# A change to a kernel

A Trainium2 kernel in raw Bass. Each change is traced through the code before it is run; then its result is given, and at the end why.

## The inputs

From the reference program:

~~~python
D_MODEL = 1024
BATCH = 1
SEQ = 256
DEPTH = 1
POOL_GROUPS = 4
POOL_WINDOWS = (2, 4, 8, 16)
POOL_GROUP_W = 128
POOL_W = POOL_GROUPS * POOL_GROUP_W
POOL_OUT_GROUP_W = D_MODEL // POOL_GROUPS
ATTN_HEADS = 16
HEAD_DIM = 64
ATTN_W = ATTN_HEADS * HEAD_DIM
Q_BLOCK = 128
N_BRANCH = 2
IN_W = POOL_W + 3 * ATTN_W + ATTN_HEADS + N_BRANCH * D_MODEL
PEER_HEADS = 8
N_KEYS = 128
N_EXPERTS = N_KEYS * N_KEYS
PEER_HALF = 128
PEER_KEY_DIM = 2 * PEER_HALF
PEER_TOPK = 16
TOK_CHUNK = 128
N_MOD = 6
EPS = 1e-6
NEG_INF = -1e30
DEPTH_2 = 2
N_A_LAYERS = DEPTH_2 // 2
N_B_LAYERS = DEPTH_2 - N_A_LAYERS
D_FF = 2816
RWKV_HEAD = 64
RWKV_HEADS = D_MODEL // RWKV_HEAD
LORA_DECAY = 64
LORA_AAA = 64
LORA_GATE = 160
RWKV_LN_EPS = 64e-5
N_SHIFT_MIX = 6
DIFF_HEAD = 64
DIFF_HEADS = D_MODEL // (2 * DIFF_HEAD)
DIFF_V_HEAD = 2 * DIFF_HEAD
NORM_EPS = 1e-6
SUBLN_EPS = 1e-5
_drawn_inputs = setup_inputs
def setup_inputs(seed=0):
    out = dict(first_inputs(seed))
    for name, value in second_inputs(seed + 1).items():
        if name != "x":
            out[name + "_2"] = value
    return out
def setup_inputs(seed=0):
    import zlib
    import numpy as np
    out = dict(_drawn_inputs(seed))
    spreads = {}
    factors = {'norm1_g': 3.675,
     'pool_scale': 4.824,
     'norm2_g': 8.656,
     'ffn_norm_2': 3.25,
     'mix_norm_2': 4.357,
     'rwkv_w1_2': 7.176,
     'rwkv_w2_2': 6.918,
     'rwkv_a0_2': 4.648,
     'rwkv_k_k_2': 64.0,
     'rwkv_k_a_2': 8.0,
     'rwkv_ln_g_2': 64.0,
     'rwkv_ln_b_2': 64.0,
     'kv_norm_2': 44.414,
     'k_norm_2': 52.389,
     'diff_q_norm_2': 64.0,
     'diff_subln_2': 64.0,
     'diff_lambda_2': 3.587}
    for name, (base, spread) in spreads.items():
        noise = np.random.default_rng([zlib.crc32(name.encode()), seed]).standard_normal(out[name].shape)
        drawn = base * np.exp(spread * noise) if base else spread * noise
        out[name] = __import__('jax').numpy.asarray(drawn.astype(out[name].dtype))
    for name, factor in factors.items():
        out[name] = (out[name] * factor).astype(out[name].dtype)
    return out
~~~

## The kernel

This version passes the check below. Parts that the changes do not touch are left out, as marked.

~~~python
import math
from contextlib import ExitStack
import concourse.bass as bass
from concourse import mybir
F32 = mybir.dt.float32
F32R = mybir.dt.float32r
U32 = mybir.dt.uint32
I32 = mybir.dt.int32
ALU = mybir.AluOpType
ACT = mybir.ActivationFunctionType
AXX = mybir.AxisListType.X
P = 128
D = 1024
T = 256
KT = D // P
TT = T // P
# ... lines 17 to 22 left out
PEER_HEADS, TOPK, NKEYS = 8, 16, 128
# ... lines 24 to 34 left out
BASE, NSLOTS = {}, 0
# ... lines 36 to 56 left out
def build_program(nc, A, out):
    ctx = ExitStack()
    with ctx:
# ... lines 60 to 62 left out
        def S(name):
            if name not in sems:
                sems[name] = ctx.enter_context(nc.semaphore(name))
            return sems[name]
# ... lines 67 to 69 left out
        x = sb("x", [P, TT, D])
        hf = sb("hf", [P, KT, T])
# ... lines 72 to 76 left out
        aux = sb("aux", [P, 6400])
        ident = sb("ident", [P, P])
        ones = sb("ones", [P, T])
        amask = sb("amask", [P, 384])
# ... lines 81 to 89 left out
        bank = [ctx.enter_context(nc.psum_tensor(f"bank{i}", [P, 512], F32)) for i in range(8)]
        def bigs(i, count=1):
            return big[:, i * SLOTW:(i + count) * SLOTW]
        def fm(flat):
            return flat.rearrange("p (k t) -> p k t", t=T)
        def tm(flat):
            return flat.rearrange("p (a d) -> p a d", a=TT)
# ... lines 97 to 106 left out
        gt1, gt2 = aux[:, 0:D], aux[:, D:2 * D]
        h2tok = aux[:, 2 * D:4 * D].rearrange("p (a d) -> p a d", a=TT)
# ... lines 109 to 113 left out
        mod_bias = [aux[:, 2 * D + 512 * b:2 * D + 512 * (b + 1)] for b in range(3)]
        mod_rows = aux[:, 2 * D + 1536:2 * D + 2048]
        c_wide = aux[:, 5632:5632 + 32 * KT].rearrange("p (k c) -> p k c", k=KT)
# ... lines 117 to 127 left out
        logf, cumf, negf, ftmp = (aux[0:HEADS, 4096 + i * T:4096 + (i + 1) * T] for i in range(4))
# ... lines 129 to 133 left out
        att_stat = aux[:, 5120:5120 + 8 * 4].rearrange("p (b n) -> p b n", b=4)
# ... lines 135 to 222 left out
            def upto(self, n):
                while self.next <= min(n, NSLOTS - 1):
                    m = self.next
                    split_hi(self.act, m, m % WRING, 16 * (m // WRING + 1))
                    self.next += 1
# ... lines 228 to 230 left out
            def upto(self, n):
                while self.next <= min(n, NSLOTS - 1):
                    split_lo(self.dve, self.next, self.next % WRING)
                    self.next += 1
# ... lines 235 to 249 left out
        def project(pe, n, hi, lo, mode, ready=None):
# ... lines 251 to 283 left out
        part_ss = stat[:, 16:24].rearrange("p (a i) -> p a i", a=TT)
        def norm_parts(n):
            if n in (0, 2):
                parts = [[(tt, slice(0, D))] for tt in range(TT)]
            elif n in (1, 4, 8):
                parts = [[(tt, slice(j * CW, (j + 1) * CW)) for tt in range(TT)] for j in range(4)]
            else:
                parts = [[(tt, slice(half * 512, (half + 1) * 512))] for tt in range(TT) for half in range(2)]
            return [(XREADY.get(n, 0) - len(parts) + i + 1, p) for i, p in enumerate(parts)]
        def norm_squares(act, n):
            seen = [0] * TT
# ... lines 295 to 302 left out
        def norm_act(act, n, hi):
            if n > 0:
                norm_squares(act, n)
            if n in SPLIT:
                for kp in range(4):
                    act.wait_ge(S("norm_hf"), 4 * n + kp + 1)
                    act.activation(hh[:, 2 * kp:2 * kp + 2, :], hf[:, 2 * kp:2 * kp + 2, :], ACT.Copy)\
                       .then_inc(S("norm_hh"), 1)
        def norm_pool(pool, n):
            pieces = sum(len(p) for _, p in norm_parts(n)) // TT
# ... lines 313 to 323 left out
        def keep_warm(pe, products, b=2):
            for _ in range(products):
                pe.matmul(bank[b][:, 0:T], ident[:, :], ones[:, :], start=True, stop=True)
        def norm_turn(pe, n):
# ... lines 328 to 330 left out
            for kp in range(4):
                if n > 0:
                    pe.wait_ge(S("x_ready"), ready[kp][0] if len(ready[0][1]) > 1 else XREADY[n])
                for k in (2 * kp, 2 * kp + 1):
                    for tt in range(TT):
                        mm = pe.transpose(bank[4 + kp][:, (k % 2) * T + tt * P:(k % 2) * T + (tt + 1) * P],
                                          x[:, tt, k * P:(k + 1) * P], ident[:, :])
                mm.then_inc(S("norm_tr"), 1)
        def norm_spread(pe, n):
            pe.wait_ge(S("norm_rstd"), n + 1)
            for tt in range(TT):
                mm = pe.matmul(bank[3][:, tt * P:(tt + 1) * P], stat[:, 4 + tt:5 + tt].to_broadcast([P, P]), ident[:, :],
# ... lines 343 to 348 left out
        def norm_dve(dve, n, scale):
# ... lines 350 to 352 left out
            for kp in range(4):
                dve.wait_ge(S("norm_tr"), 4 * n + kp + 1)
                if scale is None:
                    dve.tensor_tensor(hf[:, 2 * kp:2 * kp + 2, :], bank[4 + kp][:, :].rearrange("p (a t) -> p a t", a=2),
# ... lines 357 to 359 left out
                for k in (2 * kp, 2 * kp + 1):
                    src = bank[4 + kp][:, (k % 2) * T:(k % 2 + 1) * T]
                    v = dve.scalar_tensor_tensor(out=hf[:, k, :], in0=src, scalar=scale(k), in1=norm_row,
# ... lines 363 to 366 left out
        def norm_modulate(dve, n):
            dve.wait_ge(S("mod_dve"), MOD_DVE[f"scale{n}"])
            for kp in range(4):
                dve.wait_ge(S("norm_scaled"), 4 * n + kp + 1)
                for k in (2 * kp, 2 * kp + 1):
                    v = dve.tensor_scalar(hf[:, k, :], hf[:, k, :], modc[:, 32 + KT * n + k:33 + KT * n + k],
                                          modc[:, 16 * n + k:16 * n + k + 1], ALU.mult, ALU.add)
                v.then_inc(S("norm_hf"), 1)
        def norm_split(dve, n):
            for half in range(2):
                dve.wait_ge(S("norm_hh"), 4 * SPLIT.index(n) + 2 * half + 2)
                k0 = 4 * half
                dve.tensor_tensor(hl[:, k0:k0 + 4, :], hf[:, k0:k0 + 4, :], hh[:, k0:k0 + 4, :].bitcast(F32),
# ... lines 380 to 394 left out
        def ffn_pe(pe, f):
# ... lines 396 to 420 left out
            def down(n, i, r, first, last):
# ... lines 422 to 425 left out
                for tt in range(TT):
                    for half in range(2):
                        for a in range(2):
                            rows = slice(a * T + tt * P, a * T + (tt + 1) * P)
                            for m, (ap, wp) in enumerate(((act_hi, wh), (act_lo, wh), (act_hi, wl))):
                                mm = pe.matmul(bank[4 + 2 * tt + half][:, :], ap[:, rows],
                                               wp[:, a, half * 512:(half + 1) * 512],
# ... lines 433 to 480 left out
        def ffn_dve(dve, f, lo):
# ... lines 482 to 517 left out
            for tt in range(TT):
                for half in range(2):
                    part = x[:, tt, half * 512:(half + 1) * 512]
                    dve.scalar_tensor_tensor(out=part, in0=bank[4 + 2 * tt + half][:, :], scalar=0.5, in1=part,
# ... lines 522 to 563 left out
        CONSTS = {"ones": 1, "ident": 2, "causal": 4, "token_count": 5}
        pool_order = []
        def setup_pool(pool):
            o = Order(pool, S("pool_order"))
            pool_order.append(o)
            o(pool.memset(ident[:, :], 0.0))
# ... lines 570 to 572 left out
            pool.affine_select(out=ident[:, :], in_=ident[:, :], compare_op=ALU.not_equal, fill=1.0, base=0,
                               pattern=[[-1, P]], channel_multiplier=1).then_inc(S("consts"), 1)
            o(pool.memset(amask[:, :], 0.0))
            o.wait()
            for c0 in (0, 256):
                pool.affine_select(out=amask[:, c0:c0 + P], in_=amask[:, c0:c0 + P], compare_op=ALU.is_ge, fill=NEG,
# ... lines 579 to 588 left out
        def mod_turn_pe(pe, b):
# ... lines 590 to 599 left out
            for j in range(4):
                mm = pe.transpose(to[:, j * P:(j + 1) * P], mod_rows[:, j * P:(j + 1) * P], ident[:, :])
            mm.then_inc(S("mod_turn"), 1)
        def setup_pe(pe):
            pe.wait_ge(S("consts"), CONSTS["ident"])
            pe.wait_ge(S("c_loaded"), 16)
            pe.transpose(bank[4][:, 0:KT], c_rows, ident[0:KT, 0:KT]).then_inc(S("setup_tr"), 1)
            pe.wait_ge(S("mod_dve"), MOD_DVE["c_wide"])
            for j in range(MOD_FRONT):
# ... lines 609 to 613 left out
                if j == 6:
                    pe.wait_ge(S("params"), N_PARAMS)
                    pe.transpose(bank[1][:, 0:P], vec_rows[:, 0:P], ident[:, :])
                    pe.transpose(bank[1][:, P:NVEC], vec_rows[0:NVEC_B, P:2 * P], ident[0:NVEC_B, 0:NVEC_B])\
# ... lines 618 to 665 left out
        def block1_pe(pe):
            pe.wait_ge(S("mod_dve"), MOD_DVE["sh1_sc1"])
            keep_warm(pe, 3)
            for n in range(WIN, WIN + 22):
# ... lines 670 to 674 left out
                if n == WIN + 1:
                    pe.wait_ge(S("late_params"), N_LATE)
                    for k in range(KT):
                        mm = pe.matmul(bank[2][0:HEADS, 0:T], w_f[:, k, :], hf[:, k, :], start=(k == 0),
# ... lines 679 to 682 left out
            for g in range(4):
                for half in range(2):
                    mm = pe.matmul(bank[4 + g][:, half * T:(half + 1) * T], w_pool[:, g, half * P:(half + 1) * P],
# ... lines 686 to 691 left out
            def scores(h):
# ... lines 693 to 695 left out
                for qt in range(TT):
# ... lines 697 to 705 left out
            def turn(h):
# ... lines 707 to 709 left out
                for j in range(3):
                    mm = pe.transpose(bank[4 + h % 2][:, j * P:(j + 1) * P], att_s[:, h % 4, j * P:(j + 1) * P],
                                      ident[:, :])
# ... lines 713 to 737 left out
        def forget_softplus(act):
# ... lines 739 to 746 left out
            act.activation(mask_r, amask[:, :], ACT.Copy).then_inc(S("att_consts"), 1)
            act.wait_ge(S("consts"), CONSTS["ident"])
            act.activation(ident_r, ident[:, :], ACT.Copy).then_inc(S("att_consts"), 1)
# ... lines 750 to 762 left out
        def block1_act(act, hi):
# ... lines 764 to 771 left out
            def exps(h):
# ... lines 773 to 775 left out
                for qt in range(TT):
# ... lines 777 to 785 left out
            def y1_hi(kp):
                act.wait_ge(S("att_out"), 2 * kp + 2)
                act.activation(hh[:, 2 * kp:2 * kp + 2, :], hf[:, 2 * kp:2 * kp + 2, :], ACT.Copy).then_inc(S("y1_hi"), 1)
# ... lines 789 to 825 left out
        def pooled_gate(dve):
            dve.wait_ge(S(f"proj_free{projection_number(GB0 - 1) % 2}"), projection_number(GB0 - 1) // 2 + 1)
            dve.wait_ge(S(f"proj_free{projection_number(GB0 - 2) % 2}"), projection_number(GB0 - 2) // 2 + 1)
            for g in range(4):
                dve.wait_ge(S("pool_out"), g + 1)
                for half in range(2):
                    k = 2 * g + half
                    v = dve.scalar_tensor_tensor(out=ga[:, k, :], in0=bank[4 + g][:, half * T:(half + 1) * T],
# ... lines 834 to 836 left out
        def block1_dve(dve, lo, o):
# ... lines 838 to 854 left out
            def row_max(h):
# ... lines 856 to 858 left out
                for qt in range(TT):
                    v = dve.tensor_reduce(att_stat[:, h % 4, qt:qt + 1], bank[2 + h % 2][:, P * qt:P * qt + P * (qt + 1)],
                                          AXX, ALU.max, negate=True)
                v.then_inc(S("att_max"), 1)
            def normalise(h):
                dve.wait_ge(S("att_exp"), h + 1)
                o(dve.reciprocal(att_stat[:, h % 4, 4:6], att_stat[:, h % 4, 2:4]))
                o.wait()
                for qt in range(TT):
                    s = att_s[:, h % 4, P * qt:P * qt + P * (qt + 1)]
                    v = dve.tensor_scalar(s, s, att_stat[:, h % 4, 4 + qt:5 + qt], None, ALU.mult)
                v.then_inc(S("att_p"), 1)
            def gate(k):
                dve.wait_ge(S("att_pv"), 2 * k + 2)
                dve.tensor_tensor(hf[:, k, :], bank[6 + k % 2][:, 0:T], gb[:, k, :], ALU.mult).then_inc(S("att_gated"), 1)
                dve.wait_ge(S("att_gated"), k + 1)
                dve.tensor_tensor(hf[:, k, :], hf[:, k, :], ga[:, k, :], ALU.add).then_inc(S("att_out"), 1)
            for h in range(HEADS + 6):
                if h < HEADS:
                    row_max(h)
                if 1 <= h <= HEADS:
                    normalise(h - 1)
                if h >= 7 and h % 2 == 1:
                    gate((h - 7) // 2)
            split_rest(dve, hf, "y1_hi", 0)
            residual(dve, lo, BASE["w_out"], gt1)
        def pool_windows(dve, o):
            win = big[:, 7 * SLOTW:8 * SLOTW].rearrange("p (b g t) -> p b g t", b=2, g=4)
            src = upool
            for b, free in ((projection_number(U0) % 2, projection_number(U0) // 2 + 1),
                            (projection_number(U0 + 1) % 2, projection_number(U0 + 1) // 2 + 1)):
                dve.wait_ge(S(f"proj_free{b}"), free)
            for level in range(4):
                shift, dst = 1 << level, win[:, level % 2, :, :]
                o(dve.tensor_tensor(dst[:, level:4, shift:T], src[:, level:4, shift:T], src[:, level:4, 0:T - shift],
                                    ALU.add))
                o(dve.tensor_copy(dst[:, level:4, 0:shift], src[:, level:4, 0:shift]))
                o.wait()
                src = dst
            for g, w in enumerate(POOL_WINDOWS):
                s = win[:, g % 2, g, :]
                dve.scalar_tensor_tensor(out=pooled[:, g, 16:T], in0=s[:, 16:T], scalar=1.0 / w, in1=upool[:, g, 16:T],
                                         op0=ALU.mult, op1=ALU.subtract)
                o(dve.tensor_tensor(s[:, 0:16], s[:, 0:16], inv_count[:, g, :], ALU.mult))
            o.wait()
            for g in range(4):
                dve.tensor_tensor(pooled[:, g, 0:16], win[:, g % 2, g, 0:16], upool[:, g, 0:16], ALU.subtract)\
                   .then_inc(S("pooled"), 1)
        res_count = [0]
        def split_rest(dve, values, hi_name, hi_before):
            for half in range(2):
                k = slice(4 * half, 4 * half + 4)
                dve.wait_ge(S(hi_name), hi_before + 2 * half + 2)
                dve.tensor_tensor(hl[:, k, :], values[:, k, :], hh[:, k, :].bitcast(F32), ALU.subtract)\
                   .then_inc(S("act_split"), 1)
        def residual(dve, lo, base, gate_bc=None):
            tmp = big[:, 0:2 * 512].rearrange("p (b a c) -> p b a c", b=2, a=TT)
            for j in range(4):
                lo.upto(base + j + 2)
                b, free = evac_ready(dve, base + j)
                two = b[:, :].rearrange("p (a t) -> p a t", a=TT)
                part = x[:, :, j * CW:(j + 1) * CW]
                if gate_bc is not None:
                    dve.tensor_tensor(tmp[:, j % 2], two, gate_bc[:, j * CW:(j + 1) * CW].unsqueeze(1)
                                      .to_broadcast([P, TT, CW]), ALU.mult).then_inc(free, 1)
                    dve.wait_ge(free, projection_number(base + j) // 2 + 1)
                    dve.tensor_tensor(part, part, tmp[:, j % 2], ALU.add).then_inc(S("x_ready"), 1)
                else:
                    dve.tensor_tensor(part, part, two, ALU.add).then_inc(free, 1)
                    dve.wait_ge(free, projection_number(base + j) // 2 + 1)
                    dve.sem_inc(S("x_ready"), 1)
        QRY = BASE["query"]
        UNITS, NROW = TT * PEER_HEADS, TT * PEER_HEADS * TOPK
        GROUP, LAG = 8, 12
        STEPS = NROW + LAG
        ring_rows = [big[:, s * D:(s + 1) * D] for s in range(RROWS)]
        keys_rows = big[:, 4 * SLOTW:5 * SLOTW].rearrange("p (j c) -> p j c", c=P)
        keysT = big[:, 6 * SLOTW:7 * SLOTW].rearrange("p (j n) -> p j n", n=NKEYS)
        scores_tok = big[:, 4 * SLOTW:6 * SLOTW].rearrange("p (a n) -> p a n", a=TT)
        query = big[:, 7 * SLOTW:7 * SLOTW + 1024].rearrange("p (b i t) -> p b i t", b=2, i=2)
        diag = big[:, 7 * SLOTW + 1024:8 * SLOTW].rearrange("p (s n) -> p s n", n=P)
        v_out = big[:, 6 * SLOTW:7 * SLOTW].rearrange("p (a d) -> p a d", a=TT)
        final_gain = big[:, 5 * SLOTW:5 * SLOTW + D]
        pair_grid = hf[:, 0:2, :].rearrange("p b (i j) -> p b i j", j=TOPK)
        half_s = aux[:, 4096:4608].rearrange("p (u i k) -> p u i k", u=UNITS, i=2)
        half_i = aux[:, 4608:5120].bitcast(U32).rearrange("p (u i k) -> p u i k", u=UNITS, i=2)
        half_if = aux[:, 5120:5632].rearrange("p (u i k) -> p u i k", u=UNITS, i=2)
        sel = aux[:, 5632:5888].bitcast(U32)
        top_s = aux[:, 5888:6144]
        expert = aux[:, 6144:6400].bitcast(I32)
        sel_part = aux[:, 0:32].bitcast(U32).rearrange("p (i k) -> p i k", i=2)
        sel_rank = aux[:, 32:64].rearrange("p (i k) -> p i k", i=2)
        sel_key = aux[:, 64:96].rearrange("p (i k) -> p i k", i=2)
        gates = aux[:, 512:768]
        dots = aux[:, 768:1024]
        gate_sum = small[:, 112:128]
        def u_turn(r):
            return r + max(0, r - LAG)
        def v_turn(r):
            return min(r + LAG + 1, NROW) + r
        def row_landed(eng, turn):
            eng.wait_ge(S(f"row{turn % RROWS}"), 16 * (turn // RROWS + 1))
        def row_consumed(eng, turn):
            eng.wait_ge(S(f"row_used{turn % RROWS}"), turn // RROWS + 1)
        def unit_columns(u):
            return slice(u * TOPK, (u + 1) * TOPK)
        EARLY_HEADS = 4
        V0_DONE = P + LAG
        def keys_pe(pe):
            pe.wait_ge(S("keys"), 16)
            for g in range(4):
                for j in range(4):
                    mm = pe.transpose(bank[4 + g][:, j * P:(j + 1) * P], keys_rows[:, 4 * g + j, :], ident[:, :])
                mm.then_inc(S("keys_tr"), 1)
# ... lines 973 to 987 stand in the diff
                    pe.wait_ge(S("key_scores_read"), h - 1)
                for tt in range(TT):
                    for i in range(2):
                        c = (tt * 2 + i) * P
                        mm = pe.matmul(bank[2 + h % 2][:, c:c + P], query[:, h % 2, i, tt * P:(tt + 1) * P],
                                       keysT[:, 2 * h + i, :], start=True, stop=True)
# ... lines 994 to 1010 stand in the diff
                    row_landed(pe, turn)
                    pe.wait_ge(S("diag"), r + 1)
                    for half in range(2):
                        mm = pe.matmul(bank[4 + 2 * tt + half][:, :], diag[:, turn % RROWS, :],
                                       ring_rows[turn % RROWS][:, half * 512:(half + 1) * 512],
                                       start=(r % P == 0), stop=True, skip_group_check=True)
                    mm.then_inc(S(f"row_used{turn % RROWS}"), 1)
        def keys_act(act):
            for g in range(4):
                act.wait_ge(S("keys_tr"), g + 1)
# ... lines 1021 to 1027 stand in the diff
                       .then_inc(S("h2tok"), 1)
            def query_out(h):
                b, free = evac_ready(act, QRY + h)
                if h >= 2:
                    act.wait_ge(S("key_scores"), h - 1)
                act.activation(query[:, h % 2], b[:, :], ACT.Copy).then_inc(S("query"), 1)
                act.wait_ge(S("query"), h + 1)
                act.sem_inc(free, 1)
            def key_scores_out(h):
                act.wait_ge(S("key_scores"), h + 1)
                act.activation(scores_tok[:, :, h * 256:(h + 1) * 256], bank[2 + h % 2][:, :], ACT.Copy)\
                   .then_inc(S("key_scores_read"), 1)
            def gate_exp(u):
                act.wait_ge(S("gate_shifted"), u + 1)
                act.activation(gates[:, unit_columns(u)], gates[:, unit_columns(u)], ACT.Exp,
                               accum_out=gate_sum[:, u:u + 1]).then_inc(S("gate_exp"), 1)
            def final_squares(tt):
                act.wait_ge(S("peer_x"), tt + 1)
                act.activation(v_out[:, tt, :], x[:, tt, :], ACT.Square, accum_out=stat[:, 8 + tt:9 + tt])\
                   .then_inc(S("final_ss"), 1)
# ... lines 1048 to 1055 stand in the diff
                    if at == 4:
# ... lines 1057 to 1064 stand in the diff
                    gate_exp(unit + 1)
                if i % GROUP == 0 and 0 < i <= NROW:
                    g = i // GROUP - 1
                    row_consumed(act, u_turn(i - 1))
                    act.activation(dots[:, g * GROUP:(g + 1) * GROUP], dots[:, g * GROUP:(g + 1) * GROUP], ACT.Gelu)\
                       .then_inc(S("gelu"), 1)
                r = i - (LAG - 2)
                if 0 <= r < NROW:
                    turn = v_turn(r)
                    act.wait_ge(S("v_coef"), r // GROUP + 1)
                    if turn >= RROWS:
                        row_consumed(act, turn - RROWS)
                    act.activation(diag[:, turn % RROWS, :], ident[:, :], ACT.Copy, scale=dots[:, r:r + 1])\
                       .then_inc(S("diag"), 1)
                if i == V0_DONE + 10:
                    final_squares(0)
                if i == NROW - 20:
                    act.wait_ge(S("experts"), UNITS)
                    act.dma_start(final_gain, A["final_g"].partition_broadcast(P)).then_inc(S("final_gain"), 16)
            final_squares(1)
        def peer_pool(pool):
            norm_pool(pool, 1)
            def gather(table, r, turn):
                if turn >= RROWS:
                    row_consumed(pool, turn - RROWS)
                pool.indirect_dma_start(ring_rows[turn % RROWS], None, table,
                                        bass.IndirectOffsetOnAxis(ap=expert[:, r:r + 1], axis=0))\
                    .then_inc(S(f"row{turn % RROWS}"), 16)
            def final_rstd(tt):
                pool.wait_ge(S("final_ss"), tt + 1)
                pool.tensor_scalar(stat[:, 10 + tt:11 + tt], stat[:, 8 + tt:9 + tt], 1.0 / D, EPS, ALU.mult, ALU.add)\
                    .then_inc(S("final_ms"), 1)
                pool.wait_ge(S("final_ms"), tt + 1)
                pool.tensor_tensor(stat[:, 12 + tt:13 + tt], stat[:, 10 + tt:11 + tt], stat[:, 6:7], ALU.pow)\
                    .then_inc(S("final_rstd"), 1)
            for i in range(STEPS):
                if i < NROW:
                    if i % TOPK == 0:
                        pool.wait_ge(S("experts"), i // TOPK + 1)
                    gather(A["peer_u"][0], i, u_turn(i))
                if i >= LAG:
                    gather(A["peer_v"][0], i - LAG, v_turn(i - LAG))
                if i == V0_DONE + 20:
                    final_rstd(0)
            final_rstd(1)
        def top16(dve, o, values, tops, indices):
            n = range(len(values))
            for b in range(2):
                part = slice(8 * b, 8 * b + 8)
                for i in n:
                    o(dve.max(tops[i][:, part], values[i]))
                    yield
                o.wait()
                for i in n:
                    o(dve.max_index(indices[i][:, part], tops[i][:, part], values[i]))
                    yield
                o.wait()
                if b == 0:
                    for i in n:
                        o(dve.match_replace(values[i], tops[i][:, part], values[i], -3e38))
                        yield
                    o.wait()
        def rank_experts(dve, o, u):
            tt, h = divmod(u, PEER_HEADS)
            cols = unit_columns(u)
            grid, hot = pair_grid[:, 0], pair_grid[:, 1]
            flat_grid = grid.rearrange("p i j -> p (i j)")
            dve.wait_ge(S("key_scores_read"), h + 1)
            yield from top16(dve, o, [scores_tok[:, tt, (2 * h + i) * NKEYS:(2 * h + i + 1) * NKEYS] for i in range(2)],
                             [half_s[:, u, i, :] for i in range(2)], [half_i[:, u, i, :] for i in range(2)])
            o(dve.tensor_tensor(grid, half_s[:, u, 0, :].unsqueeze(2).to_broadcast([P, TOPK, TOPK]),
                                half_s[:, u, 1, :].unsqueeze(1).to_broadcast([P, TOPK, TOPK]), ALU.add))
            yield
            o(dve.tensor_copy(half_if[:, u], half_i[:, u]))
            yield
            o.wait()
            yield from top16(dve, o, [flat_grid], [top_s[:, cols]], [sel[:, cols]])
            o(dve.tensor_scalar(sel_part[:, 0], sel[:, cols], 4, None, ALU.logical_shift_right))
            o(dve.tensor_scalar(sel_part[:, 1], sel[:, cols], 15, None, ALU.bitwise_and))
            yield
            o.wait()
            o(dve.tensor_scalar(sel_rank[:, :, :], sel_part[:, :, :], 1.0, None, ALU.add))
            yield
            o.wait()
            rank = small[:, 80:96].unsqueeze(1).to_broadcast([P, TOPK, TOPK])
            for i in range(2):
                o(dve.tensor_tensor(hot, sel_rank[:, i].unsqueeze(2).to_broadcast([P, TOPK, TOPK]), rank, ALU.is_equal))
                yield
                o.wait()
                o(dve.tensor_tensor(hot, hot, half_if[:, u, i, :].unsqueeze(1).to_broadcast([P, TOPK, TOPK]), ALU.mult))
                yield
                o.wait()
                o(dve.tensor_reduce(sel_key[:, i], hot, AXX, ALU.add))
                yield
                o.wait()
            dve.scalar_tensor_tensor(out=expert[:, cols], in0=sel_key[:, 0], scalar=float(NKEYS), in1=sel_key[:, 1],
                                     op0=ALU.mult, op1=ALU.add).then_inc(S("experts"), 1)
            yield
            dve.tensor_tensor(gates[:, cols], top_s[:, cols],
                              top_s[:, u * TOPK:u * TOPK + 1].to_broadcast([P, TOPK]), ALU.subtract)\
               .then_inc(S("gate_shifted"), 1)
        def peer_dve(dve, lo, o):
            norm_dve(dve, 1, None)
            def dot_product(r):
                turn = u_turn(r)
                row = ring_rows[turn % RROWS]
                row_landed(dve, turn)
                dve.scalar_tensor_tensor(out=row, in0=row, scalar=1.0, in1=h2tok[:, r // P, :], op0=ALU.mult, op1=ALU.mult,
                                         accum_out=dots[:, r:r + 1]).then_inc(S(f"row_used{turn % RROWS}"), 1)
            def gate_inverse(u):
                dve.wait_ge(S("gate_exp"), u + 1)
                o(dve.reciprocal(gate_sum[:, u:u + 1], gate_sum[:, u:u + 1]))
                o.wait()
            def coefficients(g):
                c, u = slice(g * GROUP, (g + 1) * GROUP), g * GROUP // TOPK
                dve.wait_ge(S("gelu"), g + 1)
                dve.scalar_tensor_tensor(out=dots[:, c], in0=dots[:, c], scalar=gate_sum[:, u:u + 1], in1=gates[:, c],
                                         op0=ALU.mult, op1=ALU.mult).then_inc(S("v_coef"), 1)
            def add_experts(tt):
                row_consumed(dve, v_turn(tt * P + P - 1))
                for half in range(2):
                    part = slice(half * 512, (half + 1) * 512)
                    o(dve.tensor_tensor(v_out[:, tt, part], bank[4 + 2 * tt + half][:, :], gt2[:, part], ALU.mult))
                o.wait()
                dve.tensor_tensor(x[:, tt, :], x[:, tt, :], v_out[:, tt, :], ALU.add).then_inc(S("peer_x"), 1)
            def fold_masks():
                dve.wait_ge(S("masks"), 1)
                o(dve.tensor_copy(wkv_masks[DH:P, :, 0:DH], wkv_masks[DH:P, :, DH:P]))
                o.wait()
                for half in (slice(0, DH), slice(DH, P)):
                    o(dve.tensor_copy(wkv_masks[half, 0, DH:P], ident[half, half]))
                o.wait()
            def final_scale(tt):
                dve.wait_ge(S("final_rstd"), tt + 1)
# ... lines 1199 to 1210 stand in the diff
                if at == 4 and unit < PEER_HEADS - EARLY_HEADS:
                    lo.upto(QRY + unit + EARLY_HEADS + 2)
                if i < NROW:
                    dot_product(i)
                if at == 6 and unit < UNITS:
                    gate_inverse(unit)
                if i % GROUP == 1 and GROUP < i <= NROW + 1:
                    coefficients(i // GROUP - 1)
                if at == 10 and unit + 2 < UNITS:
                    ranking = rank_experts(dve, o, unit + 2)
                for _ in range(3):
                    next(ranking, None)
                if i == V0_DONE + 4:
                    add_experts(0)
                if i == NROW - 6:
                    final_scale(0)
                if i == V0_DONE + 20:
                    fold_masks()
            add_experts(1)
            final_scale(1)
        RKV = BASE["rkv"]
        dx, gate_fm = fm(bigs(0)), fm(bigs(0))
        mixed = [fm(bigs(1)), fm(bigs(2))]
        rT, kkT, keyT, vT, sig, aT = fm(bigs(3)), fm(bigs(1)), fm(bigs(4)), fm(bigs(5)), fm(bigs(6)), fm(bigs(7))
        scratch, kk_squares, growth = fm(bigs(2)), fm(aux[:, 0:SLOTW]), fm(aux[:, 2 * SLOTW:3 * SLOTW])
        lw1 = aux[:, 0:512].rearrange("p (k c) -> p k c", k=KT)
        la1 = aux[:, 512:1024].rearrange("p (k c) -> p k c", k=KT)
        lg1 = aux[:, 1024:2304].rearrange("p (k c) -> p k c", k=KT)
        lw2, la2 = aux[0:LORA, 2304:3328], aux[LORA:2 * LORA, 2304:3328]
        lg2 = [aux[:, 3328:4352], aux[0:LORA_G - P, 4352:5376]]
        mid_w, mid_a = amask[0:LORA, 0:T], amask[LORA:2 * LORA, 0:T]
        mid_g = [big[:, 5 * SLOTW:5 * SLOTW + T], big[0:LORA_G - P, 5 * SLOTW + T:5 * SLOTW + 2 * T]]
        CHUNK, CHUNKS = 64, T // 64
        chunk_mid = small[:, 0:KT * CHUNKS]
        carry = small[:, 32:32 + (CHUNKS - 1) * KT]
        y_stat, y_mean = small[:, 144:176], small[:, 176:208]
        one_minus_ka = small[:, 248:256]
        flat = "p k t -> p (k t)"
        tok_bk = bigs(6).rearrange("p (b w c) -> p b w c", b=2, w=2)
        v_tok = w_raw[(RKV + 12) % WRING][:, :].rearrange("p (c n) -> p c n", c=CHUNKS)
        y_tok = hf[:, :, :].rearrange(flat)
        def head_groups(tile2048):
            return tile2048.rearrange("p (g c) -> p g c", c=DH)
        kept = aux[:, 0:12 * 512].rearrange("p (b m n) -> p b m n", b=2, m=6)
        spare = bigs(2).rearrange("p (m n) -> p m n", m=4)
        chain_flat = w_raw[(RKV + 13) % WRING][:, :].rearrange("p (m n) -> p m n", m=4)
        state = chain_flat[:, 3]
        def group(flat512, g):
            return flat512[:, g * T:(g + 1) * T]
        def wkv_matrices(c, g):
            t_inv, n_1, n_2, key_mix, key_out, beta_out = (group(kept[:, c % 2, m], g) for m in range(6))
            return dict(T=t_inv, N1=n_1, N2=n_2, K=key_mix, RK=key_out, RB=beta_out, D=group(spare[:, 0], g),
                        Dt=group(spare[:, 1], g), D2=group(spare[:, 2], g), D2t=group(spare[:, 3], g),
                        N=group(spare[:, 0], g), E=group(chain_flat[:, 0], g), x=group(chain_flat[:, 1], g),
                        u=group(chain_flat[:, 2], g), S=group(state, g))
        PREP, CHAIN = 7, 5
        WKV = [("prep", 0, i) for i in range(PREP)]
        for _c in range(CHUNKS):
            for _i in range(PREP):
                if _c + 1 < CHUNKS:
                    WKV.append(("prep", _c + 1, _i))
                if _i < CHAIN:
                    WKV.append(("chain", _c, _i))
        WKV_DVE = [(w, c, i) for w, c, i in WKV
                   if (w == "prep" and i < 6) or (w == "chain" and (i in (2, 3) or (i == 4 and c < CHUNKS - 1)))]
        WKV_ACT = [(w, c, i) for w, c, i in WKV
                   if (w == "prep" and i > 0 and not (i == 4 and c == CHUNKS - 1)) or (w == "chain" and i in (0, 1, 4))]
        def wkv_count(steps, step, g):
            return 2 * steps.index(step) + g + 1
        def wkv_last(steps, step, g):
            earlier = [s for s in WKV[:WKV.index(step)] if s[0] == step[0] and s in steps]
            return wkv_count(steps, earlier[-1], g) if earlier else 0
        def masks_pool(pool):
            o = pool_order[0]
            for m in (*raw_masks, head_pick[:, :, :], half_ones[:, :],
                      head_rows[:, :]):
                o(pool.memset(m, 1.0))
            o.wait()
            def keep(m, pattern, base, mult, op):
                o(pool.affine_select(out=m, in_=m, compare_op=op, fill=0.0, base=base, pattern=pattern,
# ... lines 1291 to 1318 left out
        head_rstd = aux[0:HEADS // 2, SLOTW:SLOTW + 2 * T]
        def head_sums_pe(pe, i, squares):
            pe.wait_ge(S("head_squares"), 4 * (i + 1))
            for k in range(KT):
                half, i = k // 4, k % 4
                mm = pe.matmul(bank[4][0:HEADS // 2, half * T:(half + 1) * T], head_pick[:, i, :], squares[:, k, :],
# ... lines 1325 to 1349 left out
        def rwkv_pe(pe):
# ... lines 1351 to 1404 left out
            for c in range(CHUNKS):
                for k in range(KT):
                    for g in range(2):
                        ch = slice(g * DH, (g + 1) * DH)
                        mm = pe.matmul(bank[c][ch, k * DH:(k + 1) * DH], vT[ch, k, c * CHUNK:(c + 1) * CHUNK],
                                       ident[ch, ch], start=True, stop=True)
# ... lines 1411 to 1418 left out
            for kp in range(4):
                for k in (2 * kp, 2 * kp + 1):
                    for c in range(CHUNKS):
                        for g in range(2):
                            ch, col0 = slice(g * DH, (g + 1) * DH), (k % 2) * T + c * CHUNK
                            mm = pe.matmul(bank[4 + kp][ch, col0:col0 + CHUNK],
                                           y_tok[ch, c * 512 + k * DH:c * 512 + (k + 1) * DH], ident[ch, ch],
# ... lines 1426 to 1430 left out
        def wkv_pe(pe):
            for step in WKV:
                what, c, i = step
                tok = slice(c * CHUNK, (c + 1) * CHUNK)
                for g in range(2):
# ... lines 1436 to 1445 left out
                    def tiles(name):
# ... lines 1447 to 1454 left out
                        if name == "I":
                            return lambda ch, j: ident[ch, ch]
                        return lambda ch, j: m[name][ch, j * DH:(j + 1) * DH]
                    def product(to, side, *terms):
                        for j in range(4):
                            for t, (lhs, rhs) in enumerate(terms):
                                for half in range(2):
                                    ch = slice(half * DH, (half + 1) * DH)
# ... lines 1463 to 1562 left out
                        v = dve.tensor_tensor(heads(m["S"]), heads(chain_dve[:, T:2 * T]), after, ALU.mult)
                    v.then_inc(S("wkv_dve"), 1)
        def rwkv_act(act, hi):
# ... lines 1566 to 1621 left out
            act.activation(growth, hf[:, :, :], ACT.Exp, scale=DECAY).then_inc(S("decays"), 1)
            act.wait_ge(S("decays"), 1)
            act.activation(carry, carry, ACT.Exp, scale=-DECAY)
            act.activation(hf[:, :, :], hf[:, :, :], ACT.Exp, scale=-DECAY).then_inc(S("decays"), 1)
# ... lines 1626 to 1651 left out
        def rwkv_dve(dve, lo, o):
            norm_dve(dve, 3, lambda k: col("mix0", k))
            dve.wait_ge(S("norm_hf"), 16)
            o(dve.tensor_scalar(dx[:, :, 0:1], hf[:, :, 0:1], -1.0, None, ALU.mult))
            o(dve.tensor_tensor(dx[:, :, 1:T], hf[:, :, 0:T - 1], hf[:, :, 1:T], ALU.subtract))
            o.wait()
            def mix(position, m):
                for k in range(KT):
                    v = dve.scalar_tensor_tensor(out=mixed[(position - 1) % 2][:, k, :], in0=dx[:, k, :],
                                                 scalar=col(f"mu{m}", k), in1=hf[:, k, :], op0=ALU.mult, op1=ALU.add)
# ... lines 1662 to 1685 left out
            sums = hf[:, :, :].rearrange(flat)
# ... lines 1687 to 1689 left out
            for j in range(KT * TT):
# ... lines 1691 to 1738 left out
            dve.tensor_tensor(rT, rT, hf[:, :, :], ALU.mult).then_inc(S("wkv_in"), 1)
# ... lines 1740 to 1803 left out
        def kv_dve(dve, lo, o):
            norm_dve(dve, 5, lambda k: col("kv_norm", k))
            for j in range(8):
                lo.upto(KV + j + 2)
                if j >= 4:
                    b, free = evac_ready(dve, KV + j)
                    dve.tensor_copy(v_sh[:, :, (j - 4) * CW:(j - 3) * CW], b[:, :].rearrange("p (a c) -> p a c", a=TT))\
# ... lines 1811 to 1818 left out
        df_junk = big[:, 5 * SLOTW + 512:5 * SLOTW + 512 + 2 * 2 * P].rearrange("p (b a n) -> p b a n", b=2, a=TT)
# ... lines 1820 to 1825 left out
        lam_rows = aux[0:1, 0:4 * DH].rearrange("p (a b c) -> p a b c", a=2, b=2)
        lam_products = aux[0:1, 256:256 + 2 * DH].rearrange("p (a c) -> p a c", a=2)
        lam_exp, lam_row = aux[0:1, 384:386], aux[0:1, 386:387]
        distances = amask[:, :]
        def key_span(qt):
            return slice(P * qt, P * qt + P * (qt + 1))
        def distance_pool(pool):
            pool.wait_ge(S("x_ready"), XREADY[4])
            o = pool_order[0]
            for qt in range(TT):
# ... lines 1836 to 1844 left out
        def diff_pe(pe):
# ... lines 1846 to 1854 left out
            def scores(h):
                for c in range(2):
# ... lines 1857 to 1859 left out
                    for qt in range(TT):
# ... lines 1861 to 1863 left out
            def turn(h):
# ... lines 1865 to 1867 left out
                for j in range(3):
                    mm = pe.transpose(bank[4 + h % 2][:, j * P:(j + 1) * P], df_s[:, h % 3, 0, j * P:(j + 1) * P],
                                      ident[:, :])
# ... lines 1871 to 1887 left out
            for kp in range(4):
                for k in (2 * kp, 2 * kp + 1):
                    for tt in range(TT):
                        mm = pe.transpose(bank[4 + kp][:, (k % 2) * T + tt * P:(k % 2) * T + (tt + 1) * P],
                                          o_tok[:, tt, k * P:(k + 1) * P], ident[:, :])
# ... lines 1893 to 1895 left out
        def diff_act(act, hi):
# ... lines 1897 to 1906 left out
            def exps(h):
                for c in range(2):
                    act.wait_ge(S("df_max"), 2 * h + c + 1)
                    for qt in range(TT):
# ... lines 1911 to 1919 left out
            def outputs(h):
# ... lines 1921 to 1923 left out
                for qt in range(TT):
# ... lines 1925 to 1938 left out
            for kp in range(4):
                act.wait_ge(S("mix_scaled"), kp + 5)
                act.activation(hh[:, 2 * kp:2 * kp + 2, :], hf[:, 2 * kp:2 * kp + 2, :], ACT.Copy).then_inc(S("mix_out_hi"), 1)
            hi.upto(BASE["diff_o"] + 5)
        def diff_dve(dve, lo, o):
# ... lines 1944 to 1962 left out
            def mask_max(h):
# ... lines 1964 to 1970 left out
                for c in range(2):
                    dve.wait_ge(S("df_masked"), 2 * h + c + 1)
                    for qt in range(TT):
# ... lines 1974 to 1976 left out
            def combine(h):
# ... lines 1978 to 1985 left out
                for qt in range(TT):
# ... lines 1987 to 2001 left out
            dve.tensor_tensor(o3, o3, o_ss.unsqueeze(2).to_broadcast([P, TT * DIFF_HEADS, 2 * DH]), ALU.mult)\
               .then_inc(S("mix_normed"), 1)
            for kp in range(4):
                dve.wait_ge(S("mix_turned"), kp + 5)
                dve.tensor_scalar(hf[:, 2 * kp:2 * kp + 2, :], bank[4 + kp][:, :].rearrange("p (a t) -> p a t", a=2),
                                  subln_gain, None, ALU.mult).then_inc(S("mix_scaled"), 1)
            split_rest(dve, hf, "mix_out_hi", 4)
# ... lines 2009 to 2097 left out
~~~

## The check

Each version is built for the chip and then run in the instruction-level simulator with its race detector on. The run must end, and the outputs must be finite and agree with the reference within bounds. A version can fail by a data race, a semaphore race, a deadlock, NaN or inf, wrong values, a read of memory that it has not written, or a refusal by the build. The simulator fills memory that was never written with NaN and refuses most reads of bytes that still belong to an earlier tile.

## Change 1, to the kernel above

~~~diff
--- before.py
+++ after.py
@@ -973,15 +973,14 @@
         def peer_pe(pe):
             pe.wait_ge(S("keysT"), 4)
             norm_pe(pe, 1)
-            def turn_h2():
+            def turn_h2(tt):
                 pe.wait_ge(S("norm_hf"), 8)
-                for tt in range(TT):
-                    for half in range(2):
-                        for j in range(4):
-                            k = 4 * half + j
-                            mm = pe.transpose(bank[4 + 2 * tt + half][:, j * P:(j + 1) * P],
-                                              hf[:, k, tt * P:(tt + 1) * P], ident[:, :])
-                        mm.then_inc(S("h2tok_tr"), 1)
+                for half in range(2):
+                    for j in range(4):
+                        k = 4 * half + j
+                        mm = pe.transpose(bank[4 + 2 * tt + half][:, j * P:(j + 1) * P],
+                                          hf[:, k, tt * P:(tt + 1) * P], ident[:, :])
+                    mm.then_inc(S("h2tok_tr"), 1)
             def key_scores(h):
                 pe.wait_ge(S("query"), h + 1)
                 if h >= 2:
@@ -994,17 +993,16 @@
                 mm.then_inc(S("key_scores"), 1)
             for h in range(EARLY_HEADS):
                 project(pe, QRY + h, hh, hl, "F", fresh_norm(pe, 1) if h == 0 else None)
-                if h == 0:
-                    turn_h2()
-                if h >= 1:
-                    key_scores(h - 1)
+                if h < 2:
+                    turn_h2(h)
+                key_scores(h)
             pe.wait_ge(S("h2tok"), 4)
             for i in range(STEPS):
                 unit, at = divmod(i, TOPK)
                 if at == 4 and unit < PEER_HEADS - EARLY_HEADS:
                     project(pe, QRY + unit + EARLY_HEADS, hh, hl, "F")
-                if at == 9 and unit <= PEER_HEADS - EARLY_HEADS:
-                    key_scores(unit + EARLY_HEADS - 1)
+                if at == 9 and unit < PEER_HEADS - EARLY_HEADS:
+                    key_scores(unit + EARLY_HEADS)
                 if i >= LAG:
                     r = i - LAG
                     turn, tt = v_turn(r), r // P
@@ -1021,7 +1019,7 @@
                 act.activation(keysT[:, 4 * g:4 * g + 4, :], bank[4 + g][:, :], ACT.Copy).then_inc(S("keysT"), 1)
         def peer_act(act, hi):
             norm_act(act, 1, hi)
-            for tt in range(TT):
+            def h2_out(tt):
                 for half in range(2):
                     act.wait_ge(S("h2tok_tr"), 2 * tt + half + 1)
                     act.activation(h2tok[:, tt, half * 512:(half + 1) * 512], bank[4 + 2 * tt + half][:, :], ACT.Copy)\
@@ -1048,8 +1046,9 @@
             for h in range(EARLY_HEADS):
                 hi.upto(QRY + h + 2)
                 query_out(h)
-                if h >= 1:
-                    key_scores_out(h - 1)
+                key_scores_out(h)
+                if h < 2:
+                    h2_out(h)
             for i in range(STEPS):
                 unit, at = divmod(i, TOPK)
                 if unit < PEER_HEADS - EARLY_HEADS:
@@ -1057,8 +1056,8 @@
                         hi.upto(QRY + unit + EARLY_HEADS + 2)
                     if at == 6:
                         query_out(unit + EARLY_HEADS)
-                if at == 11 and unit <= PEER_HEADS - EARLY_HEADS:
-                    key_scores_out(unit + EARLY_HEADS - 1)
+                if at == 11 and unit < PEER_HEADS - EARLY_HEADS:
+                    key_scores_out(unit + EARLY_HEADS)
                 if i in (0, 2):
                     gate_exp(i // 2)
                 elif at == 8 and 1 <= unit < UNITS - 1:
@@ -1199,12 +1198,12 @@
                 dve.wait_ge(S("final_gain"), 16)
                 dve.scalar_tensor_tensor(out=x[:, tt, :], in0=x[:, tt, :], scalar=stat[:, 12 + tt:13 + tt], in1=final_gain,
                                          op0=ALU.mult, op1=ALU.mult).then_inc(S("x_ready"), 1)
-            lo.upto(QRY + 3)
-            dve.wait_ge(S("h2tok"), 4)
+            lo.upto(QRY + 2)
             for u in range(2):
-                lo.upto(QRY + u + 4)
                 for _ in rank_experts(dve, o, u):
                     pass
+                lo.upto(QRY + u + 4)
+            dve.wait_ge(S("h2tok"), 4)
             ranking = iter(())
             for i in range(STEPS):
                 unit, at = divmod(i, TOPK)
~~~

### Trace

1. The hunks, in order.
 - `turn_h2` (PE) becomes `turn_h2(tt)`: per call, two banks (4+2tt, 5+2tt), eight transposes out of `hf[:, k, tt*P:(tt+1)*P]`, two increments of `h2tok_tr`.
 - PE early loop: `turn_h2(0)` after projection 0, `turn_h2(1)` after projection 1, then `key_scores(h)` in the same iteration as projection h. In the STEPS loop, `key_scores(unit + EARLY_HEADS)` for unit < 4.
 - ACT: the `h2tok` copy loop becomes `h2_out(tt)`.
 - ACT early loop: `query_out(h)`, `key_scores_out(h)`, then `h2_out(h)` for h < 2.
 - ACT STEPS loop: `key_scores_out(unit + EARLY_HEADS)` at 11, unit < 4.
 - DVE: `lo.upto(QRY + 2)` first, then `rank_experts(0)` and `(1)`, each followed by `lo.upto(QRY + u + 4)`. `dve.wait_ge(S("h2tok"), 4)` moves from before the rankings to after them.

2. Counts of `h2tok_tr` and `h2tok`. PE gives 1, 2 in `turn_h2(0)` and 3, 4 in `turn_h2(1)`. `h2_out(0)` waits for 1, 2 and `h2_out(1)` for 3, 4. The order matches, `h2tok` reaches 4, and PE still waits for `h2tok` 4 before the V products overwrite banks 4 to 7. Consistent.

3. Can PE and ACT block each other in the early loop?
 - h=0: PE runs projection 0 and `turn_h2(0)`, then waits for `query` 1. ACT `query_out(0)` needs only projection 0. PE then issues `key_scores(0)`; ACT `key_scores_out(0)` waits for `key_scores` 1, then `h2_out(0)` finds `h2tok_tr` at 2.
 - h=1: the same shape with `query` 2, `key_scores` 2, `h2tok_tr` 4.
 - h=2: ACT `query_out(2)` waits for `key_scores` 1, PE `key_scores(2)` waits for `key_scores_read` 1; both were met at h=0.
 - h=3: each waits for 2; met.
 No cycle appears here.

4. The STEPS loop. Heads run 4 to 7 at units 0 to 3: project at 4, `query_out` at 6, `key_scores` at 9, `key_scores_out` at 11. Previously unit 0 at 9 did head 3 and unit 4 did head 7; now head 3 is done early, so eight heads are scored in both versions. The ranking of unit u=2 starts at unit 0 and needs `key_scores_read` 3, met early. u=6 starts at unit 4 and needs 7; head 6 is copied at unit 2. u=7 needs 8; head 7 is copied at unit 3. u=8 has h=0. All are met.

5. The weight halves. Does DVE feed projections 1 to 3 in time? `lo.upto(QRY + 2)` covers 0, 1, 2 before any ranking. `rank_experts(0)` needs only projection 0, so projection 3's half follows after it, through `lo.upto(QRY + 4)`. ACT's `hi.upto(QRY + h + 2)` reaches QRY+4 at h=2, which needs projections 0 and 1 and `key_scores` 2, not DVE's next step. The bodies of `split_hi` and `split_lo` are left out, but the printed dependencies do not form a loop.

6. PSUM banks of the earlier scores. `key_scores(0)` uses bank 2 and `key_scores(1)` bank 3. Bank 3 last held the norm row from `norm_spread`, read by DVE in `norm_dve`; PE passes `norm_hf` 8 in `turn_h2(0)` first, by which time the scaling into `hf` has been signalled. Banks 4 to 7 held the norm transposes, read by the same scaling. No overlap shows up.

7. SBUF: what did the moved wait protect? `wait_ge(S("h2tok"), 4)` on DVE had two jobs: `dot_product` reads `h2tok`, and that is still after the wait. The other is what `rank_experts` writes. Its lines say `grid, hot = pair_grid[:, 0], pair_grid[:, 1]`, and `pair_grid = hf[:, 0:2, :].rearrange("p b (i j) -> p b i j", j=TOPK)`. With T=256=16*16, `grid` is all of `hf[:, 0, :]` and `hot` all of `hf[:, 1, :]`. These are the columns that the PE transposes read for k=0 and k=1. Question: is each transpose finished before the ranking writes `grid`?

8. For tt=0: `turn_h2(0)` precedes `key_scores(0)` on PE. The Trainium skill's TensorE page states that matmuls start and complete in program order, so `key_scores` 1 implies those transposes are done. ACT copies and raises `key_scores_read` to 1, and DVE's `dve.wait_ge(S("key_scores_read"), h + 1)` with h=0 sees it. Ordered.

9. For tt=1: `turn_h2(1)` on PE comes after `key_scores(0)` and after projection 1. It reads `hf[:, 0, 128:256]` and `hf[:, 1, 128:256]` among others. DVE in `rank_experts(0)` waits only for `key_scores_read` 1, runs `top16` on `scores_tok`, then executes `o(dve.tensor_tensor(grid, half_s..., ALU.add))`, writing `hf[:, 0, 0:256]`. The waits in between are `o.wait()`, DVE's own order semaphore. The next `lo.upto(QRY + 4)` now stands after the ranking. So is there any edge from the transposes of tt=1 to this write, or the reverse? PE's `turn_h2(1)` waits for `norm_hf` 8, long met, and projection 1 depends on `lo` and `hi` halves issued before the ranking. Nothing from DVE's ranking is awaited. The pair is unordered in both directions.

10. Timing. After `key_scores(0)` PE runs all the matmuls of projection 1 before `turn_h2(1)`; DVE meanwhile runs about ten short `max`, `max_index` and `match_replace` instructions and then writes `grid`, later `hot`. DVE may well be first, and then `h2tok` rows for tokens 128 to 255 take pair sums instead of features. Even where PE is first, nothing orders it.

11. Remaining place: `rank_experts(1)` waits for `key_scores_read` 2, which follows `turn_h2(1)` on PE, so it is ordered. Projections 2 and 3 take `hh` and `hl`, not `hf`. Only the first ranking is exposed.

12. Weighing. Semaphore counts and progress close. The certain fault is the unordered DVE write of `hf[:, 0:2, :]` in `rank_experts(0)` against the PE read in `turn_h2(1)`. Corrupted `h2tok` would follow as wrong values, but the race detector should meet the unordered pair first. The forecast is a data race.

Verdict before the run: it fails with a data race (chance of passing: 4 in 100).

### Result

The version failed with a data race.

~~~text
RaceCondition: Single-core race (core 0)
WRITE(hf) without proper synchronization with prior op READ(hf) which is PE instruction #1782, but this WRITE is only synchronized with PE instructions through #1733.
Prior Instruction I-9823 :  PE Matmult wait:S[norm_hf]>=8 out=[dt.float32@bank6_set:[[512, 128], [1, 128]]] in=[dt.float32@ident_set:[[128, 128], [1, 128]], dt.float32@hf_set+128:[[2048, 128], [1, 128]]] start_tensor_calc=True stop_tensor_calc=True is_transpose=True tile_size=(128, 128) tile_position=(0, 0) 
Current Instruction I-5343 : DVE TensorTensor wait:S[dve_order]>=45 out=[dt.float32@hf_set:[[2048, 128], [1, 256]]] in=[dt.float32@aux_set+4096:[[6400, 128], [1, 16], [0, 16]], dt.float32@aux_set+4112:[[6400, 128], [0, 16], [1, 16]]] op=AluOpType.add  update:S[dve_order]++1
~~~

## Trying a fix

Step 9 found this. The prior READ, PE #1782 into bank6 from `hf_set+128`, is k=0 of `turn_h2(1)`; the WRITE of `hf_set` is `grid`, waiting only for `dve_order` 45. PE is synchronized through #1733 only. That write needs `h2tok_tr` 4.

~~~diff
--- before.py
+++ after.py
@@ -1132,4 +1132,6 @@
             yield from top16(dve, o, [scores_tok[:, tt, (2 * h + i) * NKEYS:(2 * h + i + 1) * NKEYS] for i in range(2)],
                              [half_s[:, u, i, :] for i in range(2)], [half_i[:, u, i, :] for i in range(2)])
+            if u == 0:
+                dve.wait_ge(S("h2tok_tr"), 4)
             o(dve.tensor_tensor(grid, half_s[:, u, 0, :].unsqueeze(2).to_broadcast([P, TOPK, TOPK]),
                                 half_s[:, u, 1, :].unsqueeze(1).to_broadcast([P, TOPK, TOPK]), ALU.add))
~~~

The fourth `h2tok_tr` increment follows all transposes, so `grid` and later `hot` are written after every read of `hf`. The new risk is a deadlock: `turn_h2(1)` needs projection 1, whose low half precedes the ranking through `lo.upto(QRY + 2)`, and nothing printed there needs DVE's ranking. A hidden fault in left-out split or projection code remains possible, but unlikely. Chance of passing: 91 in 100.

The patched version passed the check.

The patch cures the race. The run confirms it in the simulator; the patched version was not run on a chip. `top16` on `scores_tok` may still overlap `turn_h2(1)`, but the pair sums may not. "needs `h2tok_tr` 4" is false: `grid` and `hot` alias k=0 and 1, so count 3 suffices. The forecast's remaining doubt rested on left-out split and projection code.

## Why change 1 failed

The rule, from the message: a write needs synchronization with an earlier read of the same bytes by another engine. Before the change, `dve.wait_ge(S("h2tok"), 4)` stood ahead of the rankings and covered all the transposes, through ACT's copies. A result on a chip could be harmed: the Trainium skill's architecture overview calls unsynced concurrent access to the same memory a real hazard. If the write came first, `h2tok` would take pair sums (not run).

The trace in hindsight. Step 7 found the alias of `pair_grid` with `hf`, and step 9 decided the case.

Step 12 goes too far in "Corrupted `h2tok` would follow as wrong values": that needs the write to land before the transposes, and the message lists the READ as the prior operation.

Step 10's "DVE may well be first" is a timing guess, and no run on a chip is shown. Step 5 leans on the left-out `split_hi` and `split_lo`, and step 6 on left-out lines of `norm_dve`. The patched version keeps the projection and score order and reports no deadlock, which settles step 5's doubt in the simulator.

To carry over. When a wait is moved later so that work can start earlier, list every buffer the released work reads or writes, through aliases such as `pair_grid` over `hf`, and check that each access to those bytes by another engine or by the same one, where either of the two is a write (in PSUM, each access by another engine to the same bank and quadrant, reads included), is still ordered before or after it, including accesses that the same change moved later.
